# A change to a kernel

A Trainium2 kernel in Tile. Each change is traced through the code before it is run; then its result is given, and at the end why.

## The inputs

From the reference program:

~~~python
D_MODEL = 1024
BATCH = 1
SEQ = 512
DEPTH = 1
CHUNK = 64
N_META = 16
Q_BLOCK = 128
EPS = 1e-6
GLA_HEADS = 4
GLA_DK = 64
GLA_DV = 128
GLA_GATE_RANK = 16
GLA_TAU = 16.0
GLA_QK = GLA_HEADS * GLA_DK
GLA_VW = GLA_HEADS * GLA_DV
MLA_HEADS = 4
MLA_Q_RANK = 256
MLA_KV_RANK = 128
MLA_NOPE = 128
MLA_ROPE = 64
MLA_V = 128
MLA_OUT = MLA_HEADS * MLA_V
ROPE_BASE = 10000.0
D_MIX = GLA_VW + MLA_OUT
IN_WIDTHS = (GLA_QK, GLA_QK, GLA_VW, GLA_VW, GLA_GATE_RANK, MLA_Q_RANK, MLA_KV_RANK, MLA_ROPE)
D_IN = sum(IN_WIDTHS)
N_GROUPS = 8
EXPERTS_PER_GROUP = 8
N_EXPERTS = N_GROUPS * EXPERTS_PER_GROUP
TOP_K = 2
D_EXPERT = 512
MOE_BLOCK = 128
HG_HEADS = 8
HG_DK = 64
HG_DV = 64
HG_WIDTH = HG_HEADS * HG_DK
CONV_WIDTH = 512
CONV_K = 3
N_BRANCH = 2
PEER_HEADS = 8
PEER_NKEYS = 128
PEER_N = PEER_NKEYS * PEER_NKEYS
PEER_QDIM = 256
PEER_HALF = PEER_QDIM // 2
PEER_TOPK = 16
PEER_BLOCK = 128
IN_SPLITS = [HG_WIDTH] * 4 + [CONV_WIDTH] * 3 + [N_BRANCH * D_MODEL]
def setup_inputs(seed=0):
    out = dict(first_inputs(seed))
    for name, value in second_inputs(seed + 1).items():
        if name != "x":
            out[name + "_2"] = value
    return out
def setup_inputs(seed=0):
    import zlib
    import numpy as np
    out = dict(_drawn_inputs(seed))
    spreads = {}
    factors = {'mla_q_norm': 4.65,
     'mla_kv_norm': 3.791,
     'router_group_b': 11.61,
     'router_expert_b': 12.656,
     'hg_lb_logits_2': 4.142,
     'hg_out_norm_g_2': 12.171,
     'norm_final_g_2': 23.859,
     'gla_b_a': 3.236,
     'gla_out_norm': 6.238,
     'ffn_norm': 3.574,
     'norm_ffn_g_2': 10.805}
    for name, (base, spread) in spreads.items():
        noise = np.random.default_rng([zlib.crc32(name.encode()), seed]).standard_normal(out[name].shape)
        drawn = base * np.exp(spread * noise) if base else spread * noise
        out[name] = __import__('jax').numpy.asarray(drawn.astype(out[name].dtype))
    for name, factor in factors.items():
        out[name] = (out[name] * factor).astype(out[name].dtype)
    return out
~~~

## The kernel

This version passes the check below. Parts that the changes do not touch are left out, as marked.

~~~python
import math
from contextlib import ExitStack
from itertools import chain
import numpy as np
import concourse.bass as bass
import concourse.tile as tile
from concourse import mybir
from concourse._compat import with_exitstack
FT = mybir.dt.float32
FR = mybir.dt.float32r
BF = mybir.dt.bfloat16
F16 = mybir.dt.float16
I32 = mybir.dt.int32
U32 = mybir.dt.uint32
I8 = mybir.dt.int8
AF = mybir.ActivationFunctionType
OP = mybir.AluOpType
AX = mybir.AxisListType
PS = bass.MemoryType.PSUM
D = 1024
T = 512
NM = 16
L = T + NM
# ... lines 24 to 31 left out
VOFF = {}
# ... lines 33 to 40 left out
def split(k, pool, src, shape, tag, bufs, tags=None):
    nc = k.nc
    th, tl = tags or (tag + "h", tag + "l")
    hi = pool.tile(shape, FR, name=tag + "h", tag=th, bufs=bufs)
    lo = pool.tile(shape, FR, name=tag + "l", tag=tl, bufs=bufs)
    nc.scalar.activation(hi, src, AF.Copy)
    nc.vector.tensor_tensor(lo, src, hi.bitcast(FT), op=OP.subtract)
    return hi, lo
def mm3(k, outs, wh, wl, xh, xl, first=True, last=True):
    nc = k.nc
    kc = wh.shape[1]
    for c in range(kc):
        for n, (w, x) in enumerate(((wh, xh), (wh, xl), (wl, xh))):
            for o, s in outs:
                nc.tensor.matmul(o, w[:, c, :], x[:, c, s], start=first and c == 0 and n == 0,
                                 stop=last and c == kc - 1 and n == 2)
def phase_a(k):
    tc, nc, I = k.tc, k.nc, k.I
    hT = k.hT
    X0 = slice(NM, L)
    halves = (slice(0, HL), slice(HL, L))
    with ExitStack() as ctx:
        sb = ctx.enter_context(tc.tile_pool(name="a_sb", bufs=1, reuse_waits="tile"))
        wk = ctx.enter_context(tc.tile_pool(name="a_wk", bufs=2, reuse_waits="tile"))
        pools = ctx.enter_context(ExitStack())
        ps = pools.enter_context(tc.tile_pool(name="a_ps", bufs=2, reuse_waits="tile", space=PS))
        def pm(n=1, parts=128):
            if n == 1:
                t = ps.tile([128, 512], FT, name="mm", tag="mm", bufs=4)
            else:
                t = ps.tile([128, 2, 512], FT, name="uu", tag="uu", bufs=2)
            return t
        gain = lambda n, c: k.vecs[:, VOFF[n] + c:VOFF[n] + c + 1]
        xg = [sb.tile([128, 8, L], FR, name=f"xg{i}", tag="big", bufs=2) for i in range(2)]
        xh, xl = xg
        rstd = sb.tile([128, L], FT, name="rstd")
# ... lines 77 to 101 left out
        sq = wk.tile([128, L], FT, name="sums", tag="t528", bufs=5)
# ... lines 103 to 116 left out
        def evac(dst, p, s=None):
# ... lines 118 to 127 left out
        def unit512(w, c0, dst, uu=False):
# ... lines 129 to 154 left out
        nc.scalar.activation(e, e, AF.Exp, scale=-1.0)
# ... lines 156 to 175 left out
            el = wk.tile([128, L], FT, name="el", tag="t528", bufs=5)
# ... lines 177 to 300 left out
        wh, wl = split(k, wk, wkv[:, :, 512:], [128, 1, 512], "w8", 2)
# ... lines 302 to 328 left out
        t = wk.tile([128, L], FT, name="ts", tag="t528", bufs=5)
# ... lines 330 to 342 left out
        scale = 192.0 ** -0.5
        def mla_scores(h, j):
            a, c = h % 2, h // 2
            rows = slice(64 * a, 64 * a + 64)
# ... lines 347 to 350 left out
            for n, (i, a0, a1) in enumerate(parts):
                nc.tensor.matmul(p[:, i, :a1 - a0], qn[:, h, q], kn[:, h, a0:a1], start=True, stop=False,
                                 skip_group_check=True)
# ... lines 354 to 356 left out
            nc.tensor.matmul(p[:, i, a1 - a0 - 64:a1 - a0], mrow, nrow, start=False, stop=True,
                             skip_group_check=True)
            np_ = len(parts)
            w_ = parts[0][2]
            src = p[:, :np_, :w_]
# ... lines 362 to 386 left out
        def gla_out(u):
            o = slice(128 * u, 128 * u + 128)
            wh, wl = (wk.tile([128, 4, 128], FR, name=f"wo{n}", tag=f"w8{n}", bufs=2) for n in "hl")
# ... lines 390 to 397 left out
        steps = [(h, j) for h in range(4) for j in range(4)]
        ahead, Ps = 2, {}
        GA, GO = {1: 3}, [2, 4, 6, 8, 10, 12, 14, 16]
        for i in range(len(steps) + ahead):
# ... lines 402 to 408 left out
            if i >= ahead:
                h, j = steps[i - ahead]
                if j == 0:
                    po = ps.tile([128, 512], FT, name="mm", tag="mm", bufs=4)
# ... lines 413 to 418 left out
        ps8 = ctx.enter_context(tc.tile_pool(name="a_ps8", bufs=1, reuse_waits="tile", space=PS))
        po = [ps8.tile([128, 512], FT, name=f"po{u}") for u in range(8)]
        for c in range(4):
            if c % 2 == 0:
                w = k.load(I["w_out"][2 + c // 2], [128, 2, 1024])
            wh, wl = split(k, wk, w[:, c % 2], [128, 1024], "w8", 2)
# ... lines 425 to 435 left out
def col_sums(k, out, xs, t0s=(0, 128, 256, 384)):
    for j, t0 in enumerate(t0s):
# ... lines 438 to 442 left out
def col_rsqrt(k, pool, v, tag, out=None):
    nc = k.nc
    tt, ts = nc.vector.tensor_tensor, nc.vector.tensor_scalar
# ... lines 446 to 448 left out
    tt(t, y, y, op=OP.mult)
    tt(t, t, v, op=OP.mult)
# ... lines 451 to 453 left out
    k.behind = a.ins, b.ins
# ... lines 455 to 459 left out
def phase_b(k):
    tc, nc, I = k.tc, k.nc, k.I
    G, E = 16, 64
    gain = lambda n, c: k.vecs[:, VOFF[n] + c:VOFF[n] + c + 1]
    hx = k.hT[:, :, NM:]
    with ExitStack() as ctx:
        sb = ctx.enter_context(tc.tile_pool(name="b_sb", bufs=1, reuse_waits="tile"))
        wk = ctx.enter_context(tc.tile_pool(name="b_wk", bufs=2, reuse_waits="tile"))
        ps = ctx.enter_context(tc.tile_pool(name="b_ps", bufs=1, reuse_waits="tile", space=PS))
        k.ring2 = (ctx.enter_context(tc.tile_pool(name="b_ring", bufs=10, reuse_waits="tile")), 10)
        def pm(tag="m", bufs=2):
            return ps.tile([128, 512], FT, name="p" + tag, tag=tag, bufs=bufs)
# ... lines 472 to 485 left out
        tt, ts, stt = nc.vector.tensor_tensor, nc.vector.tensor_scalar, nc.vector.scalar_tensor_tensor
        act = nc.scalar.activation
        gb = k.vecs[:, VOFF["ffn_norm"]:VOFF["ffn_norm"] + 8, None].to_broadcast([128, 8, 72])
        tt(wr, wr, gb, op=OP.mult)
        sums = pm("g", 1)
# ... lines 491 to 503 left out
        rstd = col_rsqrt(k, sb, v, "rs")
        u3 = [sb.tile([128, 4, D], BF, name=f"u{n}") for n in range(3)]
        def rows(c4):
# ... lines 507 to 523 left out
        gl, el = lt[:, :, 0:8], lt[:, :, 8:72]
# ... lines 525 to 527 left out
        t8 = sb.tile([128, 4, 8], FT, name="t8")
        io8 = iof[:, None, 0:8].to_broadcast([128, 4, 8])
        io64 = iof[:, None, 0:64].to_broadcast([128, 4, 64])
        nc.vector.tensor_reduce(col(0), gl, axis=AX.X, op=OP.max)
        tt(t8, gl, bc(col(0), 8), op=OP.is_equal)
        stt(t8, t8, -64.0, io8, op0=OP.mult, op1=OP.add)
        nc.vector.tensor_reduce(col(1), t8, axis=AX.X, op=OP.min)
        ts(col(1), col(1), 64.0, None, op0=OP.add)
        t9 = sb.tile([128, 4, 8], FT, name="t9")
        tt(t9, io8, bc(col(1), 8), op=OP.not_equal)
# ... lines 538 to 547 left out
        o1 = sb.tile([128, 4, 64], FT, name="o1")
# ... lines 549 to 552 left out
        tt(mask, o1, o2, op=OP.add)
# ... lines 554 to 566 left out
        behind = []
        def gather(g, place=place, late=False):
            sg = wk.tile([128, 4, 4, 32], BF, name="sg", bufs=2)
            for j in range(4):
                behind.append(tt(sg[:, j], place[:, j, 4 * g:4 * g + 4, None].to_broadcast([128, 4, 32]), io32,
                                 op=OP.is_equal).ins)
            xs = wk.tile([128, 8, 128], FT, name="xs", bufs=2)
            def part(c4):
                p = pm("x", 2)
                for c in range(4):
                    o = slice(512 * c4 + 128 * c, 512 * c4 + 128 * c + 128)
                    for j in range(4):
                        for n, u in enumerate(u3):
                            nc.tensor.matmul(p[:, 128 * c:128 * c + 128], u[:, j, o], sg[:, j],
                                             start=j == 0 and n == 0, stop=j == 3 and n == 2)
                for c in range(4):
                    act(xs[:, 4 * c4 + c], p[:, 128 * c:128 * c + 128], AF.Copy, scale=gain("ffn_norm", 4 * c4 + c))
            def finish():
                part(1)
                pa = pm("m", 2)
                for j in range(4):
                    nc.tensor.matmul(pa[:, 0:17], sg[:, j], aux[:, j, g], start=j == 0, stop=j == 3)
                ga = wk.tile([128, 4], FT, name="ga", bufs=2)
                t = wk.tile([128, 17], FT, name="gt", bufs=2)
                nc.vector.tensor_copy(t, pa[:, 0:17])
                t3 = t[:, 0:12].rearrange("p (a b) -> p a b", a=3)
                stt(t3, t3, 1.0, k.blk4[:, None, :].to_broadcast([128, 3, 4]), op0=OP.mult, op1=OP.mult,
                    accum_out=ga[:, 0:1])
                tt(ga[:, 2:4], t[:, 12:15:2], t[:, 13:16:2], op=OP.add)
                tt(ga[:, 1:2], ga[:, 3:4], t[:, 16:17], op=OP.add)
                st = flat("st", FR)
                ts(st, io1, ga[:, 2:3], None, op0=OP.is_equal)
                return ga, st
            part(0)
            return xs, finish if late else finish()
        def experts(g, nxt, after=None, which=None, early=()):
            xs, fin = nxt
# ... lines 604 to 613 left out
            ga, st = fin
# ... lines 615 to 621 left out
            ht = flat("ht").rearrange("p (a b) -> p a b", a=4)
            act(ht, p.rearrange("p (a b) -> p a b", a=4), AF.Copy)
            pd = [pm("x", 2) for _ in range(2)]
            for half in range(2):
                ws = [k.load(I["expert_down"][4 * g + e, half], [128, 2, 1024], which) for e in range(4)]
                for f in range(2):
                    for n in range(2):
                        for e in range(4):
                            s = slice(32 * e, 32 * e + 32)
                            nc.tensor.matmul(pd[n][s], ht[:, 2 * half + f, s], ws[e][:, f, 512 * n:512 * n + 512],
                                             start=half == 0 and f == 0, stop=half == 1 and f == 1,
                                             skip_group_check=True)
# ... lines 634 to 646 left out
        with tc.issue_after(behind[-1]):
# ... lines 648 to 661 left out
            rp = sb.tile([128, 3, 4], BF, name="rp")
# ... lines 663 to 686 left out
        _, vals = nc.values_load_multi_w_load_instructions(
# ... lines 688 to 698 left out
def phase_c(k):
    tc, nc, I = k.tc, k.nc, k.I
    gain = lambda n, c: k.vecs[:, VOFF[n] + c:VOFF[n] + c + 1]
    tt, ts, stt = nc.vector.tensor_tensor, nc.vector.tensor_scalar, nc.vector.scalar_tensor_tensor
    act = nc.scalar.activation
    hx = k.hT[:, :, NM:]
    with ExitStack() as ctx:
        sb = ctx.enter_context(tc.tile_pool(name="c_sb", bufs=1, reuse_waits="tile"))
        wk = ctx.enter_context(tc.tile_pool(name="c_wk", bufs=2, reuse_waits="tile"))
        ps = ctx.enter_context(tc.tile_pool(name="c_ps", bufs=1, reuse_waits="tile", space=PS))
        k.ring2 = (ctx.enter_context(tc.tile_pool(name="c_ring", bufs=2, reuse_waits="tile")), 2)
        hg = ctx.enter_context(ExitStack())
        hp = hg.enter_context(tc.tile_pool(name="c_hg", bufs=2, reuse_waits="tile"))
        def pm(tag="m", bufs=4):
            return ps.tile([128, 512], FT, name="p" + tag, tag=tag, bufs=4)
        def tmp(name, shape=(128, T), dt=FT):
            return wk.tile(list(shape), dt, name=name, tag="t", bufs=7)
        xh, xl = [sb.tile([128, 8, T], FR, name=f"xg{i}", tag="big", bufs=2) for i in range(2)]
        gg = sb.tile([128, 2, 8], FT, name="gg")
# ... lines 718 to 720 left out
        sums = [pm("h") for _ in range(2)]
# ... lines 722 to 766 left out
        pieces = {}
        def unit(name, i):
# ... lines 769 to 774 left out
            wh, wl = split(k, wk, w[:, :, o:o + 128], [128, 8, 128], "w8", 2)
# ... lines 776 to 780 left out
        for c in range(8):
            if c % 4 == 0:
                w = k.load(I["w2_v"][c // 4], [128, 4, 512])
            if c % 2 == 0:
                wh, wl = split(k, wk, w[:, c % 4:c % 4 + 2], [128, 2, 512], "w8", 2)
# ... lines 786 to 829 left out
        acc = hp.tile([128, 8, 128], FT, name="acc", bufs=1)
# ... lines 831 to 834 left out
        def hg_core(i, z):
# ... lines 836 to 867 left out
            def scores(n, kx, m, t0, d=None):
                w = lambda t: t.rearrange("p (x y) -> p x y", y=2 * m)[:, :, t0:t0 + m]
                qx = qxs[n % 2]
# ... lines 871 to 900 left out
            po = pm("h", 4)
# ... lines 902 to 925 left out
        hg.close()
        mp = ctx.enter_context(tc.tile_pool(name="c_mp", bufs=1, reuse_waits="tile"))
        ah, al, bh, bl = (mp.tile([128, 4, T], FR, name=n) for n in ("ah", "al", "bh", "bl"))
        m = mp.tile([128, 8, T], FT, name="m")
        for y, h, l in ((ya, ah, al), (yb, bh, bl)):
            for i in range(4):
                act(h[:, i], y[:, i], AF.Copy)
                tt(l[:, i], y[:, i], h[:, i].bitcast(FT), op=OP.subtract)
        def branch(name, u, h, l):
            if u % 4 == 0:
                pieces[name] = k.load(I["w2_" + name][u // 4], [128, 4, 512])
            o = 128 * (u % 4)
            wh, wl = split(k, wk, pieces[name][:, :, o:o + 128], [128, 4, 128], "w8", 2)
            p = pm("h", 4)
            mm3(k, [(p, slice(0, T))], wh, wl, h, l)
            return p
        gates = []
        for u in range(8 + 1):
            if u < 8:
                gates.append([tmp("ga"), tmp("gb")])
                for t, n in zip(gates[u], ("ga", "gb")):
                    tt(t, unit(n, u), r12[:, 0], op=OP.mult)
                    act(t, t, AF.Sigmoid)
            if u >= 1:
                v = u - 1
                ga, gb = gates[v]
                tt(m[:, v], branch("wa", v, ah, al), ga, op=OP.mult)
                tt(gb, branch("wb", v, bh, bl), gb, op=OP.mult)
                tt(m[:, v], m[:, v], gb, op=OP.add)
        mh, ml = [sb.tile([128, 8, T], FR, name=f"m{i}", tag="big", bufs=2) for i in range(2)]
        for u in range(8):
            act(mh[:, u], m[:, u], AF.Copy)
            tt(ml[:, u], m[:, u], mh[:, u].bitcast(FT), op=OP.subtract)
        sums = pm("h")
        for u in range(8):
            if u % 2 == 0:
                w = k.load(I["w2_out"][u // 2], [128, 8, 256])
            o = 128 * (u % 2)
            wh, wl = split(k, wk, w[:, :, o:o + 128], [128, 8, 128], "w8", 2)
            p = pm()
            mm3(k, [(p, slice(0, T))], wh, wl, mh, ml)
            tt(hx[:, u], hx[:, u], p, op=OP.add)
            sq = tmp("sq")
            act(sq, hx[:, u], AF.Square)
            group_sums(k, sums, u, sq)
        sq = tmp("sums")
        nc.vector.tensor_copy(sq, sums)
        pt = pm("h")
        group_cols(k, sq, pt)
        ts(k.rcol[:, 0], pt[:, 0:4], 1.0 / D, EPS, op0=OP.mult, op1=OP.add)
        k.rstd = col_rsqrt(k, sb, k.rcol[:, 0], "rd", k.rcol[:, 1])
    k.ring2 = (None, 0)
def phase_d(k):
    tc, nc, I = k.tc, k.nc, k.I
    gain = lambda n, c: k.vecs[:, VOFF[n] + c:VOFF[n] + c + 1]
# ... lines 981 to 1043 stand in the diff
            r = ep.tile([128, 128], FT, name="rep", tag="rep", bufs=2)[:, :n]
# ... lines 1045 to 1071 stand in the diff
            for o, a0, a1, nb in ((0, 0, 4, 16), (64, 4, 16, 4)):
                sh = [128, 8, a1 - a0, nb]
                tt(cand[:, :, o:o + (a1 - a0) * nb].rearrange("p h (a b) -> p h a b", b=nb),
                   tv[0][:, j, :, a0:a1, None].to_broadcast(sh), tv[1][:, j, :, None, 0:nb].to_broadcast(sh), op=OP.add)
            for h in range(8):
                top16(top[:, h], cand[:, h], pos[:, h], 112)
                if h % 3 == 2:
                    yield
            sm = ep.tile([128, 8], FT, name="sm", bufs=2)
            smb = sm[:, :, None].to_broadcast([128, 8, 16])
            nc.vector.tensor_copy(sm, top[:, :, 0])
            tt(top, top, smb, op=OP.subtract)
            act(top, top, AF.Exp)
            nc.vector.tensor_reduce(sm, top, axis=AX.X, op=OP.add)
            nc.vector.reciprocal(sm, sm)
            tt(top, top, smb, op=OP.mult)
            px = ep.tile([128, 4, 128], U32, name="px", bufs=1)
            pf = pos.rearrange("p h k -> p (h k)")
            ts(px[:, 0], pf, 4, None, op0=OP.logical_shift_right)
            ts(px[:, 1], pf, 15, None, op0=OP.bitwise_and)
            ts(px[:, 2], pf, 2, None, op0=OP.logical_shift_right)
            ts(px[:, 3], pf, 3, None, op0=OP.bitwise_and)
            pxf = ep.tile([128, 4, 128], F16, name="pxf", bufs=1)
            nc.vector.tensor_copy(pxf, px)
            ts(pxf[:, 2], pxf[:, 2], -12.0, None, op0=OP.add)
            pm64 = ep.tile([128, 128], I8, name="pm64", bufs=1)
            ts(pm64, pxf[:, 0], 3.5, None, op0=OP.is_gt)
            for n in range(2):
                nc.vector.copy_predicated(pxf[:, n], pm64, pxf[:, 2 + n])
            res = ep.tile([128, 2, 128], FT, name="res", bufs=2)
            yield
            for side in range(2):
                act(tie.rearrange("p n (h k) -> p n h k", h=8),
                    ti[side][:, j].rearrange("p h n -> p n h")[:, :, :, None].to_broadcast([128, 16, 8, 16]), AF.Copy)
                tt(eq, pxf[:, side, None, :].to_broadcast([128, 16, 128]), ion, op=OP.is_equal)
                tt(eq, eq, tie, op=OP.mult)
                for n in (8, 4, 2):
                    tt(eq[:, 0:n], eq[:, 0:n], eq[:, n:2 * n], op=OP.add)
# ... lines 1110 to 1125 stand in the diff
                act(g, p[:, 256:384], AF.Copy, scale=2.0 ** 15)
                gh = ep.tile([128, 128], F16, name="gh", bufs=1)
                nc.vector.tensor_copy(gh, g)
# ... lines 1129 to 1275 stand in the diff
                act(y[:, h[i]], out[j][i], AF.Square, accum_out=ss[:, i:i + 1])
            tt(ss[:, 2:3], ss[:, 0:1], ss[:, 1:2], op=OP.add)
            act(ss[:, 2:3], ss[:, 2:3], AF.Sqrt, scale=1.0 / D, bias=k.eps)
            nc.vector.reciprocal(ss[:, 3:4], ss[:, 2:3])
            for i, q in enumerate((nc.sync, nc.scalar)):
                stt(y[:, h[i]], out[j][i], ss[:, 3:4], gain_row[:, h[i]], op0=OP.mult, op1=OP.mult)
                q.dma_start(k.out[128 * j:128 * j + 128, h[i]], y[:, h[i]])
@with_exitstack
def body(ctx, tc, I, out):
    nc = tc.nc
    k = K()
    k.tc, k.nc, k.I, k.out = tc, nc, I, out
    cp = ctx.enter_context(tc.tile_pool(name="consts", bufs=1))
    rg = ctx.enter_context(tc.tile_pool(name="ring", bufs=RING))
    k.ring2, k.nload = (None, 0), 0
    def load(src, shape, which=None):
        three = len(src.shape) == 3
        pool, n2 = k.ring2
        k.nload += 1
        pool = rg if which == 1 or which is None and k.nload % (RING + n2) >= n2 else pool
        t = pool.tile([128, 2048], FT, name="w", tag="w")
        n = math.prod(shape[1:])
        v = t[:, :n]
        v3 = v.rearrange("p (a b) -> p a b", a=shape[1]) if len(shape) == 3 else v
# ... lines 1300 to 1306 stand in the diff
        nc.sync.dma_start(k.hT[:, 2 * i:2 * i + 2], I["h0T"][:, 2 * i:2 * i + 2])
    cst = cp.tile([128, len(CONSTS), 128], FT, name="cst")
    nc.scalar.dma_start(cst, I["consts"])
    k.ident, k.ones, k.cmask, k.before, blk4, k.ones64 = (cst[:, i] for i in range(len(CONSTS)))
    k.blk4, k.pick = blk4[:, 0:4], blk4[:, 4:5]
    k.rcol = cp.tile([128, 2, 4], FT, name="rcol")
    k.eps = cp.tile([128, 1], FT, name="eps")
    nc.gpsimd.memset(k.eps, EPS)
    phase_a(k)
    phase_b(k)
    phase_c(k)
    phase_d(k)
def _fm(w):
    kk, n = w.shape
    return w.reshape(kk // 128, 128, n).transpose(1, 0, 2)
def _pieces(w, n=256):
    return np.ascontiguousarray(np.stack([_fm(w[:, i:i + n]).reshape(128, -1) for i in range(0, w.shape[1], n)]))
def _kpieces(w, kc=2):
    n = w.shape[1]
    return np.ascontiguousarray(w.reshape(-1, kc, 128, n).transpose(0, 2, 1, 3).reshape(-1, 128, kc * n))
def layout(inp):
    g = lambda n: np.asarray(inp[n])
    A = {}
    h0 = np.concatenate([g("meta_tokens"), g("x")[0]], axis=0)
    A["h0T"] = np.ascontiguousarray(_fm(h0.T))
    cols = []
    rb = np.concatenate([g("router_group_b")[0], g("router_expert_b")[0]])
# ... lines 1334 to 1337 left out
    for n, w in _VECS:
        v = vec[n] if n in vec else g(n).reshape(-1)
        cols.append(v.reshape(w, 128).T)
    A["vecs"] = np.ascontiguousarray(np.concatenate(cols, axis=1))
    idx = np.arange(128)
    con = {"ident": np.eye(128), "ones": np.ones((128, 128)),
           "before": idx[:, None] < idx[None, :],
           "blk4": np.where(idx[None, :] < 4, idx[:, None] // 32 == idx[None, :], idx[:, None] % 32 == 0),
           "ones64": idx[:, None] // 64 == idx[None, :] // 64,
           "chunk_causal": (idx[:, None] // 64 == idx[None, :] // 64) & (idx[:, None] <= idx[None, :])}
    A["consts"] = np.ascontiguousarray(np.stack([con[n].astype(np.float32) for n in CONSTS], axis=1))
    inv = np.float32(10000.0) ** (-np.arange(0, 64, 2, dtype=np.float32) / np.float32(64))
    ang = np.arange(L, dtype=np.float32)[:, None] * inv[None, :]
    c, s = np.cos(ang).T, np.sin(ang).T
    A["rope"] = np.ascontiguousarray(
        np.stack([np.concatenate([c, c, c, c]), np.concatenate([-s, s, -s, s])], axis=1).astype(np.float32))
    w = g("w_in")[0]
    q, kk, v, r, al, ql, kvl, kr = np.split(w, np.cumsum([256, 256, 512, 512, 16, 256, 128]), axis=1)
    flat = lambda a: np.ascontiguousarray(_fm(a).reshape(128, -1))
    A["w_in0"] = flat(np.concatenate([kvl, kr, al], axis=1))
# ... lines 1358 to 1363 left out
    sw = np.concatenate([ro[:, :, 32:], ro[:, :, :32]], axis=2)
    A["w_qb"] = flat(np.concatenate([nope.reshape(256, 512), ro.reshape(256, 256), sw.reshape(256, 256)], axis=1))
# ... lines 1366 to 1375 left out
    A["level_masks"] = np.ascontiguousarray(np.stack(
        [(s_ == t_)[:, 0::2], ((s_ == t_) | (s_ + 1 == t_))[:, 1::2]]
        + [((s_ // (2 * m) == t_ // (2 * m)) & (s_ % (2 * m) < m))[:, idx % (2 * m) >= m] for m in LEVELS[1:]],
        axis=1).astype(np.float32))
# ... lines 1380 to 1400 left out
    arrays, I = {}, {}
    for n, a in layout(inputs).items():
        arrays["in_" + n] = a
        I[n] = nc.dram_tensor("in_" + n, a.shape, mybir.dt.from_np(a.dtype), kind="ExternalInput").ap()
# ... lines 1405 to 1409 left out
~~~

## The check

Each version is built for the chip and then run in the instruction-level simulator with its race detector on. The run must end, and the outputs must be finite and agree with the reference within bounds. A version can fail by a data race, a semaphore race, a deadlock, NaN or inf, wrong values, a read of memory that it has not written, or a refusal by the build. The simulator fills memory that was never written with NaN and refuses most reads of bytes that still belong to an earlier tile. Tile gives a tile its slot at its first write; tiles of one tag take their slots in the order in which the code first writes them, while other ready work may be reordered; a deadlock over slots is found when the kernel is built.

## Change 1, to the kernel above

~~~diff
--- before.py
+++ after.py
@@ -981,63 +981,48 @@
     tt, ts, stt = nc.vector.tensor_tensor, nc.vector.tensor_scalar, nc.vector.scalar_tensor_tensor
     act = nc.scalar.activation
     hx = k.hT[:, :, NM:]
-    NJ, JG, TB, ND, NB = 128, 4, 32, 384, 3
-    NG = ND // TB
-    JS, G0, U0, RT, NG2 = 72, 20, 30, 2, 122
+    NJ, JG, TB, ND, NS = 128, 4, 32, 256, 2
+    NG, N0 = ND // TB, 128 * NS
+    JR, JA = 56, 28
+    JL = NJ - JR
+    RT, GU = 3, 3
     with ExitStack() as ctx:
         dr = ctx.enter_context(tc.tile_pool(name="d_dram", bufs=1, space=bass.MemoryType.DRAM))
         sb = ctx.enter_context(tc.tile_pool(name="d_sb", bufs=1, reuse_waits="tile"))
-        wk = ctx.enter_context(tc.tile_pool(name="d_wk", bufs=2, reuse_waits="tile"))
         pg = ctx.enter_context(tc.tile_pool(name="d_pg", bufs=2, reuse_waits="tile", space=PS))
         early = ctx.enter_context(ExitStack())
         ep = early.enter_context(tc.tile_pool(name="d_ep", bufs=1, reuse_waits="tile"))
         ps = early.enter_context(tc.tile_pool(name="d_ps", bufs=1, reuse_waits="tile", space=PS))
         def pm(tag="a", bufs=3):
             return (pg if tag == "g" else ps).tile([128, 512], FT, name="p" + tag, tag=tag, bufs=bufs)
-        def tmp(name, n=T):
-            return wk.tile([128, T], FT, name=name, tag="t", bufs=5)[:, :n]
-        ek = ep.tile([128, 3584], FT, name="ek", tag="gs", bufs=2)
-        keys = ek[:, 0:2048].rearrange("p (a b) -> p a b", a=16)
-        tv = [ek[:, 2048 + 512 * i:2560 + 512 * i].rearrange("p (j h k) -> p j h k", j=4, h=8) for i in range(2)]
-        ti = [ek[:, 3072 + 256 * i:3328 + 256 * i].bitcast(F16).rearrange("p (j h k) -> p j h k", j=4, h=8)
-              for i in range(2)]
-        el = ep.tile([128, 4096], FT, name="el", tag="gs", bufs=2)
-        f16s = lambda o: el[:, o:o + 1024].bitcast(F16).rearrange("p (n k) -> p n k", n=16)
-        tie, eq, ion = f16s(0), f16s(1024), f16s(2048)
-        cand = el[:, 3072:3968].rearrange("p (h c) -> p h c", h=8)
-        nc.scalar.dma_start(keys, I["peer_keys"])
+        tv = [ep.tile([128, 4, 8, 16], FT, name=f"tv{i}") for i in range(2)]
+        ti = [ep.tile([128, 4, 8, 16], F16, name=f"ti{i}") for i in range(2)]
+        tie, eq, ion = (ep.tile([128, 16, 128], F16, name=n) for n in ("tie", "eq", "ion"))
+        cand = ep.tile([128, 8, 112], FT, name="cand")
         nc.gpsimd.iota(ion, pattern=[[1, 16], [0, 128]], base=0, channel_multiplier=0,
                        allow_small_or_imprecise_dtypes=True)
         io = ep.tile([128, 128], F16, name="io")
         nc.gpsimd.iota(io, pattern=[[1, 128]], base=0, channel_multiplier=0, allow_small_or_imprecise_dtypes=True)
         rstd = pm("g", 2)
         col_rows(k, rstd, k.rstd)
-        xh, xl = [sb.tile([128, 8, T], FR, name=f"xg{i}") for i in range(2)]
-        ht = sb.tile([128, D], FT, name="ht")
-        xs = []
-        for c4 in range(2):
-            p = pm("o")
-            for c in range(4 * c4, 4 * c4 + 4):
-                u = tmp("u")
-                with tc.issue_after(xs[c - 2] if c > 1 else k.behind[1]):
-                    stt(u, hx[:, c], gain("norm_ffn_g_2", c), rstd, op0=OP.mult, op1=OP.mult)
-                act(xh[:, c], u, AF.Copy)
-                xs.append(tt(xl[:, c], u, xh[:, c].bitcast(FT), op=OP.subtract).ins)
-                nc.tensor.transpose(p[:, 128 * (c % 4):128 * (c % 4) + 128], u[:, ND:], k.ident)
-            act(ht[:, 512 * c4:512 * c4 + 512], p, AF.Copy)
-        gdr = dr.tile([NG, 128, NJ, TB], FT, name="gdr")
-        stage = {}
-        pieces = {}
-        def u_chunk(j, dst):
-            if j % 2 == 0:
-                pieces["u"] = k.load(I["peer_u"][j // 2], [128, 2, 1024])
-            w = pieces["u"][:, j % 2].rearrange("p (a b) -> p a b", a=8)
-            with tc.high_priority(100):
-                wh, wl = split(k, wk, w, [128, 8, 128], "w8", 3)
-            pace[0] = wh[:, 0, 0:1].bitcast(FT)
-            p = pm() if j < JS else pm("g", 2)
-            mm3(k, [(p[:, :ND], slice(0, ND))], wh, wl, xh, xl)
-            act(dst, p[:, :ND], AF.Gelu)
+        x = sb.tile([128, 8, T], FT, name="x")
+        ht = [sb.tile([128, D], FT, name=f"ht{j}") for j in range(NS)]
+        for c in range(8):
+            stt(x[:, c], hx[:, c], gain("norm_ffn_g_2", c), rstd, op0=OP.mult, op1=OP.mult)
+        hdr = dr.tile([128, 8, T], FT, name="hdr")
+        nc.scalar.dma_start(hdr, hx)
+        k.free_h()
+        qx = ExitStack()
+        qp = qx.enter_context(tc.tile_pool(name="d_qp", bufs=1, reuse_waits="tile", side="right"))
+        keys = qp.tile([128, 16, 128], FT, name="keys")
+        nc.scalar.dma_start(keys, I["peer_keys"])
+        scores = qp.tile([128, 16, 2, 128], FT, name="scores")
+        def rows_of(j):
+            for c4 in range(2):
+                p = pm("o", 3)
+                for c in range(4):
+                    nc.tensor.transpose(p[:, 128 * c:128 * c + 128], x[:, 4 * c4 + c, 128 * j:128 * j + 128], k.ident)
+                act(ht[j][:, 512 * c4:512 * c4 + 512], p, AF.Copy)
         def top16(vals, src, idx, n):
             nc.vector.max(vals[:, 0:8], src)
             nc.vector.max_index(idx[:, 0:8], vals[:, 0:8], src)
@@ -1045,27 +1030,29 @@
             nc.vector.match_replace(r, vals[:, 0:8], src, -3.0e38)
             nc.vector.max(vals[:, 8:16], r)
             nc.vector.max_index(idx[:, 8:16], vals[:, 8:16], r)
-        ia = sb.tile([128, 128], I32, name="ia")
-        gg = sb.tile([128, 128], FT, name="gg")
-        hk = ep.tile([128, 4, ND], FT, name="hk")
+        def best(side, h, j, src):
+            ix = ep.tile([128, 2, 16], U32, name="ix", bufs=2)
+            for i in range(2):
+                top16(tv[side][:, j + i, h], src[:, 128 * i:128 * i + 128], ix[:, i], 128)
+            nc.vector.tensor_copy(ti[side][:, j:j + 2, h], ix)
         def first(h):
             w = k.load(I["peer_wq"][h], [128, 8, 256])
             for side in range(2):
-                with tc.issue_after(k.behind[0]), \
-                        tc.issue_after(k.behind[1] if h + side == 0 else xs[7 - 3 * (h == 0)]):
-                    wh, wl = split(k, wk, w[:, :, 128 * side:128 * side + 128], [128, 8, 128], "w8", 3)
                 p = pm()
-                mm3(k, [(p, slice(0, T))], wh, wl, xh, xl)
-                q = tmp("q")
+                for c in range(8):
+                    nc.tensor.matmul(p, w[:, c, 128 * side:128 * side + 128], x[:, c], start=c == 0, stop=c == 7)
+                q = ep.tile([128, T], FT, name="q", bufs=3)
                 act(q, p, AF.Copy)
-                p = pm("o")
+                p = pm("o", 3)
                 for j in range(4):
                     o = slice(128 * j, 128 * j + 128)
                     nc.tensor.matmul(p[:, o], q[:, o], keys[:, 2 * h + side], start=True, stop=True)
-                ix = ep.tile([128, 4, 16], U32, name="ix", bufs=2)
-                for j in range(4):
-                    top16(tv[side][:, j, h], p[:, 128 * j:128 * j + 128], ix[:, j], 128)
-                nc.vector.tensor_copy(ti[side][:, :, h], ix)
+                best(side, h, 0, p)
+                act(scores[:, 2 * h + side], p[:, 256:].rearrange("p (a b) -> p a b", a=2), AF.Copy)
+        ia = [sb.tile([128, 128], I32, name=f"ia{j}") for j in range(NS)]
+        iat = [sb.tile([128, 128], I32, name=f"iat{j}") for j in range(NS)]
+        gg = [sb.tile([128, 128], FT, name=f"gg{j}") for j in range(NS)]
+        hk = ep.tile([128, 4, ND], FT, name="hk")
         def second(j):
             top = ep.tile([128, 8, 16], FT, name="top", bufs=2)
             pos = ep.tile([128, 8, 16], U32, name="pos", bufs=2)
@@ -1110,16 +1097,18 @@
                 tt(res[:, side], eq[:, 0], eq[:, 1], op=OP.add)
                 yield
             gt = top.rearrange("p h k -> p (h k)")
-            if j == NB:
-                nc.vector.tensor_copy(gg, gt)
+            p = pm("o", 3)
+            if j < NS:
+                nc.vector.tensor_copy(gg[j], gt)
                 n = ep.tile([128, 128], FT, name="nn", bufs=1)
                 stt(n, res[:, 0], 128.0, res[:, 1], op0=OP.mult, op1=OP.add)
-                nc.vector.tensor_copy(ia, n)
+                nc.vector.tensor_copy(ia[j], n)
+                nc.tensor.transpose(p[:, 0:128], n, k.ident)
+                act(iat[j], p[:, 0:128], AF.Copy)
             else:
-                p = pm("o")
-                for n, x in enumerate((res[:, 0], res[:, 1], gt)):
-                    nc.tensor.transpose(p[:, 128 * n:128 * n + 128], x, k.ident)
-                o = slice(128 * j, 128 * j + 128)
+                for n, y in enumerate((res[:, 0], res[:, 1], gt)):
+                    nc.tensor.transpose(p[:, 128 * n:128 * n + 128], y, k.ident)
+                o = slice(128 * (j - NS), 128 * (j - NS) + 128)
                 for n in range(2):
                     act(hk[:, n, o], p[:, 128 * n:128 * n + 128], AF.Copy)
                 g = ep.tile([128, 128], FT, name="g15", bufs=1)
@@ -1129,147 +1118,170 @@
                 nc.vector.tensor_copy(hk[:, 2, o], gh)
                 tt(hk[:, 3, o], g, gh, op=OP.subtract)
             yield
-        def gates():
+        gdr = dr.tile([NG, 128, JL, TB], FT, name="gdr")
+        def gates(ge):
             for tb in range(NG):
-                gs = ep.tile([128, NJ, TB], FT, name="gs", tag="gs", bufs=2)
-                for t8 in range(TB // 8):
-                    for t4 in range(2):
-                        p = pm("g", 2)
-                        o1, oh, ol = (ep.tile([128, 4, 128], F16, name=f"o{n}", bufs=3) for n in range(3))
-                        for i in range(4):
-                            t = tb * TB + 8 * t8 + 4 * t4 + i
-                            c = lambda n: hk[:, n, t:t + 1]
-                            ts(o1[:, i], io, c(0), None, op0=OP.is_equal)
-                            ts(oh[:, i], io, c(1), c(2), op0=OP.is_equal, op1=OP.mult)
-                            ts(ol[:, i], io, c(1), c(3), op0=OP.is_equal, op1=OP.mult)
-                            for n, o in enumerate((oh, ol)):
-                                nc.tensor.matmul(p[:, 128 * i:128 * i + 128], o1[:, i], o[:, i],
-                                                 start=n == 0, stop=n == 1)
-                        act(gs[:, :, 8 * t8 + 4 * t4:8 * t8 + 4 * t4 + 4].rearrange("p j t -> p t j"),
-                            p.rearrange("p (t j) -> p t j", t=4), AF.Copy, scale=2.0 ** -15)
-                    yield
+                gs = ep.tile([128, JL, TB], FT, name="gs", bufs=1)
+                for t4 in range(TB // 4):
+                    t0 = tb * TB + 4 * t4
+                    p = pm("g", 2)
+                    o1, oh, ol = (ep.tile([128, 4, 128], F16, name=f"o{n}", bufs=2) for n in range(3))
+                    for i in range(4):
+                        c = lambda n: hk[:, n, t0 + i:t0 + i + 1]
+                        ts(o1[:, i], io, c(0), None, op0=OP.is_equal)
+                        ts(oh[:, i], io, c(1), c(2), op0=OP.is_equal, op1=OP.mult)
+                        ts(ol[:, i], io, c(1), c(3), op0=OP.is_equal, op1=OP.mult)
+                        for n, o in enumerate((oh, ol)):
+                            nc.tensor.matmul(p[:, 128 * i:128 * i + 128], o1[:, i], o[:, i], start=n == 0, stop=n == 1)
+                    p3 = p.rearrange("p (t j) -> p t j", t=4)
+                    act(gs[:, :, 4 * t4:4 * t4 + 4].rearrange("p j t -> p t j"), p3[:, :, JR:], AF.Copy,
+                        scale=2.0 ** -15)
+                    for i, j0 in ((0, 0), (1, JA)):
+                        g = ge[i][:, :, t0:t0 + 4].rearrange("p j t -> p t j")
+                        stt(g, p3[:, :, j0:j0 + g.shape[2]], 2.0 ** -15, g, op0=OP.mult, op1=OP.mult)
+                    if t4 % 2:
+                        yield
                 nc.scalar.dma_start(gdr[tb], gs)
-        pace = [None]
-        out = {}
-        def residual(po, j, alone=False):
+        pieces = {}
+        def u_chunk(j, dst):
+            if j % 2 == 0:
+                pieces["u"] = k.load(I["peer_u"][j // 2], [128, 2, 1024])
+            w = pieces["u"][:, j % 2].rearrange("p (a b) -> p a b", a=8)
+            p = pm("g", 2) if j >= JR else pm()
             for c in range(8):
-                nc.tensor.matmul(po[c // 4][:, 128 * (c % 4):128 * (c % 4) + 128], hx[:, c, 128 * j:128 * j + 128],
-                                 k.ident, start=alone, stop=alone, skip_group_check=True)
-        def paced_rows():
-            r = sb.tile([128, D], FT, name="rows", bufs=4)
-            nc.gpsimd.tensor_copy(r[:, 0:1], pace[0])
+                nc.tensor.matmul(p[:, :ND], w[:, c], x[:, c, N0:], start=c == 0, stop=c == 7)
+            act(dst, p[:, :ND], AF.Gelu)
+        out, rp = {}, [None]
+        def residual(po, j):
+            for c in range(8):
+                nc.tensor.matmul(po[c // 4][:, 128 * (c % 4):128 * (c % 4) + 128], hres[0][:, c, 128 * j:128 * j + 128],
+                                 k.ident, start=False, stop=False, skip_group_check=True)
+        hres = [None]
+        def gather(rows, idx):
+            pool, bufs = rp[0]
+            r = pool.tile([128, D], FT, name="rows", bufs=bufs)
+            nc.gpsimd.indirect_dma_start(out=r, out_offset=None, in_=rows,
+                                         in_offset=bass.IndirectOffsetOnAxis(ap=idx, axis=0))
             return r
-        dots = sb.tile([128, 128], FT, name="dots")
-        def gather(rows, n):
-            r = paced_rows()
-            nc.gpsimd.indirect_dma_start(out=r, out_offset=None, in_=rows,
-                                         in_offset=bass.IndirectOffsetOnAxis(ap=ia[:, n:n + 1], axis=0))
-            return r
-        def gathered_u():
+        def gathered_u(j):
+            dots = sb.tile([128, 128], FT, name=f"dots{j}")
             for n in range(128):
-                r = gather(I["peer_u_rows"], n)
-                stt(r, r, 1.0, ht, op0=OP.mult, op1=OP.mult, accum_out=dots[:, n:n + 1])
+                r = gather(I["peer_u_rows"], ia[j][:, n:n + 1])
+                stt(r, r, 1.0, ht[j], op0=OP.mult, op1=OP.mult, accum_out=dots[:, n:n + 1])
                 yield
             act(dots, dots, AF.Gelu)
-            tt(dots, dots, gg, op=OP.mult)
-        def gathered_v():
-            acc = sb.tile([128, D], FT, name="acc")
-            po = [pm("g", 2) for _ in range(2)]
-            residual(po, NB, True)
-            for n in range(128):
-                r = gather(I["peer_v"], n)
-                if n == 0:
-                    for i in range(2):
-                        o = slice(512 * i, 512 * i + 512)
-                        stt(acc[:, o], r[:, o], dots[:, 0:1], po[i], op0=OP.mult, op1=OP.add)
-                else:
-                    stt(acc, r, dots[:, n:n + 1], acc, op0=OP.mult, op1=OP.add)
-                yield
-            out[NB] = acc[:, 0:512], acc[:, 512:1024]
+            tt(gg[j], dots, gg[j], op=OP.mult)
+        def gathered_v(j, z, po):
+            p = pm("g", 2)
+            nc.tensor.transpose(p[:, 0:128], gg[j], k.ident)
+            act(z.rearrange("p (g y) -> p g y", g=4)[:, :, 0::33], p[:, 0:128].rearrange("p (g r) -> p g r", g=4), AF.Copy)
+            held = []
+            def add(r, rows):
+                for i in range(2):
+                    for g in range(4):
+                        o = 1024 * g + 32 * r
+                        nc.tensor.matmul(po[i][32 * g:32 * g + 32], z[:, o:o + 32], rows[g][:, 512 * i:512 * i + 512],
+                                         start=r == 0, stop=r == 31, skip_group_check=True)
+            for r in range(32):
+                rows = []
+                for g in range(4):
+                    rows.append(gather(I["peer_v"], iat[j][:, 32 * g + r:32 * g + r + 1]))
+                    yield
+                add(r, rows)
+                if r == 0:
+                    residual(po, j)
         def pull(g, n):
             for _ in range(n):
                 if next(g, 0) == 0:
                     return False
             return True
-        def routing():
-            for j in (NB, 0, 1, 2):
+        def routing(ge):
+            for h in range(8):
+                for side in range(2):
+                    best(side, h, 2, scores[:, 2 * h + side].rearrange("p a b -> p (a b)"))
+                yield
+            for j in (2, 3):
                 yield from second(j)
-            yield from gates()
+            yield from gates(ge)
         for h in range(8):
             first(h)
-        rt, ga = routing(), chain(gathered_u(), gathered_v())
-        for n in range(JS):
-            if n % JG == 0:
-                st = stage[n // JG] = dr.tile([128, JG, ND], FT, name=f"st{n // JG}")
-            ge = tmp("ge", ND)
-            u_chunk(n, ge)
-            nc.scalar.dma_start(st[:, n % JG], ge)
-            if n >= G0:
-                pull(ga, (n - G0 + 1) * U0 // (JS - G0) - (n - G0) * U0 // (JS - G0))
+            if h < NS:
+                rows_of(h)
+        for j in range(NS):
+            for _ in second(j):
+                pass
+        rp[0] = sb, 5
+        qx.close()
+        gp = ctx.enter_context(tc.tile_pool(name="d_ge", bufs=1, reuse_waits="tile", side="right"))
+        ge = [gp.tile([128, n, ND], FT, name=f"ge{i}") for i, n in enumerate((JA, JR - JA))]
+        rt, ga = routing(ge), chain(*(gathered_u(j) for j in range(NS)))
+        taken = [0]
+        def some(n):
+            taken[0] += n
+            pull(ga, n)
+        for n in range(JR):
+            u_chunk(n, ge[n // JA][:, n % JA])
             pull(rt, RT)
+            some(GU)
         while pull(rt, 1):
-            pass
+            some(1)
         early.close()
         lp = ctx.enter_context(tc.tile_pool(name="d_lp", bufs=2, reuse_waits="tile"))
         po = ctx.enter_context(tc.tile_pool(name="d_po", bufs=1, reuse_waits="tile", space=PS))
-        for j in range(NB):
+        for j in range(NS, 4):
             out[j] = [po.tile([128, 512], FT, name=f"o{j}{i}") for i in range(2)]
-        ng, nf = NJ // JG, (NJ - JS) // JG
-        order = sorted(range(ng), key=lambda g: (g - JS // JG + 0.1) / nf if g >= JS // JG else (g + 0.9) / (ng - nf))
-        pairs = [(g, JG * g + j) for g in order for j in range(0, JG, 2)]
-        g4s, gls, ges = {}, {}, {}
+        hres[0] = lp.tile([128, 8, T], FT, name="hres", bufs=1)
+        nc.scalar.dma_start(hres[0], hdr)
+        z = lp.tile([128, 4096], FT, name="z", bufs=1)
+        nc.gpsimd.memset(z, 0.0)
+        def sums():
+            for j in range(NS):
+                p = [po.tile([128, 512], FT, name=f"os{i}", tag=f"os{i}") for i in range(2)]
+                yield from gathered_v(j, z, p)
+                if j < NS - 1:
+                    y = lp.tile([128, D], FT, name="y0", bufs=1)
+                    for i in range(2):
+                        act(y[:, 512 * i:512 * i + 512], p[i], AF.Copy)
+                    out[j] = y[:, 0:512], y[:, 512:1024]
+                else:
+                    out[j] = p
+        ng, nl = NJ // JG, JL // JG
+        order = sorted(range(ng), key=lambda g: (g - JR // JG + 0.1) / nl if g >= JR // JG else (g + 0.9) / (ng - nl))
+        ns = [JG * g + j for g in order for j in range(JG)]
+        g4, gl = [None], {}
         def ahead(i):
-            if i < len(pairs):
-                g, n2 = pairs[i]
-                if n2 % JG == 0:
-                    g4s[g] = lp.tile([128, NG, JG, TB], FT, name="g4", bufs=2)
-                    nc.scalar.dma_start(g4s[g], gdr[:, :, JG * g:JG * g + JG].rearrange("b p j t -> p b j t"))
-                    if g in stage:
-                        gls[g] = lp.tile([128, JG, ND], FT, name="gl", bufs=2)
-                        nc.scalar.dma_start(gls[g], stage[g])
-                if g not in stage:
-                    for n in (n2, n2 + 1):
-                        ges[n] = lp.tile([128, ND], FT, name="ge", bufs=4)
-                        u_chunk(n, ges[n])
-        def add(steps):
-            for t, n, wh, wl, vh, vl in steps:
-                o = slice(128 * t, 128 * t + 128)
-                for a, b in ((wh, vh), (wh, vl), (wl, vh)):
-                    for i in range(2):
-                        nc.tensor.matmul(out[t][i], a[:, o], b[:, 512 * i:512 * i + 512],
-                                         start=n == 0 and a is wh and b is vh, stop=n == NJ - 1 and a is wl,
-                                         skip_group_check=True)
-                if n == 0:
-                    residual(out[t], t)
-        ahead(0)
-        left = 256 - U0
-        for i, (g, n2) in enumerate(pairs):
-            ahead(i + 1)
-            vp = k.load(I["peer_v"].rearrange("(a j) d -> a j d", j=NJ)[:, n2:n2 + 2], [128, 2, 1024])
-            ops = []
-            for j in range(2):
-                n = n2 + j
-                vh, vl = split(k, lp, vp[:, j], [128, D], "v", 2)
-                W = tmp("W", ND)
-                b = lambda t: t.rearrange("p (a b) -> p a b", b=TB)
-                ge = gls[g][:, n % JG] if g in stage else ges.pop(n)
-                tt(b(W), g4s[g][:, :, n % JG], b(ge), op=OP.mult)
-                wh, wl = split(k, lp, W, [128, ND], "w", 6)
-                pace[0] = vh[:, 0:1].bitcast(FT)
-                x = (2 * i + j, wh, wl, vh, vl)
-                if i + 1 < len(pairs):
-                    add([(t, *x) for t in range(NB)])
-                else:
-                    ops.append(x)
-                m = 2 * i + j
-                pull(ga, min(left, (m + 1) * left // NG2) - min(left, m * left // NG2))
-            add([(t, *x) for t in range(NB) for x in ops])
-        while pull(ga, 1):
+            if i < NJ and ns[i] >= JR:
+                n = ns[i]
+                if n % JG == 0:
+                    g4[0] = lp.tile([128, NG, JG, TB], FT, name="g4", bufs=2)
+                    nc.scalar.dma_start(g4[0], gdr[:, :, n - JR:n - JR + JG].rearrange("b p j t -> p b j t"))
+                w = gl[n] = lp.tile([128, ND], FT, name="gl", bufs=4)
+                u_chunk(n, w)
+                b = w.rearrange("p (a b) -> p a b", b=TB)
+                tt(b, b, g4[0][:, :, n % JG], op=OP.mult)
+        rows_left = chain(ga, sums())
+        left = 128 * NS * 2 - min(128 * NS, taken[0])
+        AH = 2
+        for i in range(AH):
+            ahead(i)
+        for i, n in enumerate(ns):
+            ahead(i + AH)
+            if i % 2 == 0:
+                vp = k.load(I["peer_v"].rearrange("(a j) d -> a j d", j=NJ)[:, n:n + 2], [128, 2, 1024])
+            w = gl.pop(n) if n >= JR else ge[n // JA][:, n % JA]
+            for t in range(ND // 128):
+                for c in range(2):
+                    nc.tensor.matmul(out[NS + t][c], w[:, 128 * t:128 * t + 128], vp[:, i % 2, 512 * c:512 * c + 512],
+                                     start=i == 0, stop=i == NJ - 1, skip_group_check=True)
+                if i == 0:
+                    residual(out[NS + t], NS + t)
+            pull(rows_left, (i + 1) * left // NJ - i * left // NJ)
+        while pull(rows_left, 1):
             pass
-        gain_row = sb.tile([128, D], FT, name="ht")
+        gain_row = sb.tile([128, D], FT, name="ht0")
         nc.scalar.dma_start(gain_row, I["final_gain"])
-        for j in [NB] + list(range(NB)):
-            y = sb.tile([128, D], FT, name="rows", bufs=4)
+        for j in range(4):
+            y = sb.tile([128, D], FT, name="rows", bufs=5)
             ss = lp.tile([128, 4], FT, name="ss", bufs=4)
             h = [slice(512 * i, 512 * i + 512) for i in range(2)]
             for i in range(2):
@@ -1300,7 +1312,9 @@
         nc.sync.dma_start(v3 if three else v, src)
         return v3
     k.load = load
-    k.hT = cp.tile([128, 8, L], FT, name="hT")
+    hp = ctx.enter_context(ExitStack())
+    k.free_h = hp.close
+    k.hT = hp.enter_context(tc.tile_pool(name="h", bufs=1, side="right", reuse_waits="tile")).tile([128, 8, L], FT, name="hT")
     k.vecs = cp.tile([128, NV], FT, name="vecs")
     nc.scalar.dma_start(k.vecs, I["vecs"])
     for i in range(4):
~~~

### Trace

1. The diff, hunk by hunk.
 - Constants: `ND` 384→256, `NS = 2`, `JR, JA = 56, 28`, `JL = 72`, `RT, GU = 3, 3`, `NG = 8`, `N0 = 256`.
 - Pools: `wk` goes. `tv`, `ti`, `tie`, `eq`, `ion`, `cand` become own tiles of `ep`. `x` is plain FT. `hx` is saved to DRAM `hdr` and `hT` freed. `qp` on the right side holds `keys` and `scores`.
 - `best`/`first`: tiles 0 and 1 are ranked at once, tiles 2 and 3 later from `scores`.
 - `second`: tiles 0 and 1 give `ia`, `iat`, `gg`; tiles 2 and 3 give `hk`.
 - `gates(ge)`: the first 56 columns are multiplied into `ge` in place, the other 72 go to `gdr`.
 - `gathered_v`: TensorE sums through `z` into PSUM tags `os0`, `os1`.
 - Main loop: `u_chunk` writes into `ge`; the late loop uses `g4`, `gl`, `hres`.
 - `body`: `hT` moves to a right-side pool.

2. SBUF space, early part. New `sb`: `x` 16384, two `ht` 8192, eight 512-byte tiles 4096, five `rows` 20480, in all 49152 bytes. `ep` comes to about 57.8 KB, with `gs` at 72·32·4 = 9216. `ge` is 56·256·4 = 57344. The sum is about 164 KB. The old version had `sb` about 59 KB, `wk` about 35 KB, `ep` about 58 KB and `hT` 16896 live throughout, about 169 KB. The new total is smaller, so space raises no objection here. The late part also shrinks: `hres` 16384, `z` 16384, `g4` 8192, `gl` 4096 and `y0` 4096 stand against the old split buffers.

3. PSUM banks. Early: `g` 2, `a` 3, `o` 3, eight in all. Late: `g` 2, four `o{j}{i}`, `os0` and `os1`, eight in all. That fits exactly the eight banks per partition that the Trainium skill's PSUM page gives.

4. Does anything read `hT` after `k.free_h()`? `x` and `hdr` are issued before it. `residual` now reads `hres[0]`, loaded by `nc.scalar.dma_start(hres[0], hdr)`. No later line uses `hx`, so this closes.

5. Is the `z` diagonal right? `[:, :, 0::33]` over 1024 gives 32 positions, 33·31 = 1023 being the last. Slice `o = 1024 * g + 32 * r` of width 32 holds position 33r at its column r, and every other column is zero from the memset. So output partition 32g+r gets gates of token 32g+r times rows from `iat[j][:, 32 * g + r...]`, which are that token's 128 slots. `start=r == 0` clears one bank × one quadrant per g, as the skill's PSUM page states for trn2, so the four groups do not clear each other. `residual` is emitted after `add(0, ...)`, once every column has been overwritten. Correct.

6. Rows ring. `gathered_v` holds four `rows` tiles before `add` uses them, and `bufs=5`. `gathered_u` needs one at a time. The fifth gather can start, and the next waits for `add`, which is already emitted by then. No cycle appears.

7. `iat`: `n` is at most 16383, exact in fp32; the transpose goes to PSUM and `act(iat[j], p[:, 0:128], AF.Copy)` writes int32 in SBUF. ScalarE may read PSUM. Legal.

8. Gates into `ge`: the deciding lines are `g = ge[i][:, :, t0:t0 + 4]...` and `stt(g, p3[:, :, j0:j0 + g.shape[2]], 2.0 ** -15, g, op0=OP.mult, op1=OP.mult)`. For i=0 the `stt` reads all 28 columns of `ge[0]`, for i=1 all 28 of `ge[1]`. Who has written those before the first such read? Only `u_chunk(n, ge[n // JA][:, n % JA])` writes them, one column per trip of `for n in range(JR)`.

9. Yields counted by hand. `routing` yields once per h in its `best` loop: 8. `second(j)` yields at h = 2 and h = 5 (2), after `res` (1), once per side (2) and at the end (1): 6. Two calls give 12. So 20 yields precede `gates`. `gates` yields at odd `t4`, 4 per `tb`, 32 in all. The whole routing is 52 yields.

10. Pulls counted. `pull(rt, RT)` makes 3 `next` calls per trip; a yielded None is not equal to 0, so none stops it. Trip n=0 does pulls 1–3, n=5 does 16–18, n=6 does 19–21. Pull 21 resumes after the end of `second(3)` and enters `gates`, running `t4` 0 and 1 with `tb` 0.

11. State at that moment: `u_chunk` has been traced for n = 0..6, so `ge[0]` columns 0..6 are written. Columns 7..27 of `ge[0]` and all of `ge[1]` are unwritten; `ge[1]` gets its first write only at n=28. The `stt` for i=0 reads columns 7..27 and the one for i=1 reads the whole tile slice. Routing ends at about n=17, long before n=55.

12. Could the scheduler move the later `u_chunk` writes ahead? Dependencies follow the order in which the code issues accesses: the `act(dst, ...)` of n=7 comes after the `stt` and overwrites bytes it read and wrote, so it waits behind it. Nothing initialises `ge` either: the only memset in this part is on `z`. The suspicion stands, on every schedule.

13. What lies in those bytes? `gp` is on the right side, where `hT` and then `keys` and `scores` lived. The bytes are either never written or still those of an earlier tile, and a read of the latter is refused. Had the run gone on, later `u_chunk` writes would also replace gated columns by ungated ones, giving wrong values.

14. Late loop, briefly. `ahead(i + AH)` fills `gl[n]` two trips before its use, with four `gl` buffers. `vp` is loaded at even i, where `n` is even because `ns` is made of groups of four. `g4[0]` is reloaded at `n % JG == 0`. These close.

15. Weighing: space, banks, the diagonal sum and the saved residual hold. The one certain fault is the gate multiplication, which reaches `ge` at n=6 with 49 of 56 columns unwritten. It is met in the early part, before any wrong value could be compared. The forecast is a read of memory not yet written, or still another tile's; NaN is the nearest alternative name for it.

Verdict before the run: it reads memory that it has not written, or goes out of bounds (chance of passing: 4 in 100).

### Result

The version read memory that it had not written, or went out of bounds.

~~~text
RuntimeError: Attempt to read data for sbuf tensor ge0_16254 (id: 1765) accessed memory that's potentially conflicting with
  - bh_14307 (line 928, id: 1512)
  - bl_14308 (line 928, id: 1513)
  - m_14309 (line 929, id: 1514)
~~~

## Trying a fix

Steps 8 to 11 found this fault. The refused read is of `ge0_16254`, and its unwritten columns still belong to `bh`, `bl` (line 928) and `m` (line 929) of phase C, not to the tiles that step 13 named. The gates must follow all 56 `u_chunk` writes.

~~~diff
--- before.py
+++ after.py
@@ -1203,5 +1203,4 @@
             for j in (2, 3):
                 yield from second(j)
-            yield from gates(ge)
         for h in range(8):
             first(h)
@@ -1224,4 +1223,5 @@
             pull(rt, RT)
             some(GU)
+        rt = chain(rt, gates(ge))
         while pull(rt, 1):
             some(1)
~~~

Every column of `ge[0]` and `ge[1]` is written before the first gating `stt`, and none is written again. The 32 yields of `gates` bring `taken` from 168 to 200, so `left` is 312: 56 first-half gathers and 256 second-half ones. No tile or bank is added. The untried risks are the late loop, with `z`, `hres` and the `rows` ring, and `scores` read after `qx.close()`; the failing run already passed those reads. Chance of passing: 85 in 100.

The patched version passed the check.

The pass confirms that gating after the 56 `u_chunk` writes cures the fault; it was not run on a chip. `taken`, 200, and `left`, 312, follow from the code. In "none is written again" the `stt` itself rewrites each gated column. In the code's order the patch no longer interleaves `gates` with `u_chunk`, though only the in-place `stt` needs to come after the writes; the 72 columns that go to `gdr` do not.

## Why change 1 failed

The rule, that most reads of bytes which still belong to an earlier tile are refused, comes from the stated check. Before the change `gates` gated nothing in place: it stored its results only in `gs` and `gdr`, and the late loop multiplied each finished activation into a fresh `W`.

A chip would be harmed too, by the code's own order (not run): unfilled columns would be multiplied, then overwritten ungated for the tokens already processed.

The trace in hindsight. The forecast was right. Steps 8 to 11 decided it, and their counts hold: 20 yields before `gates`, 52 in all, pull 21 at n=6, 49 of 56 columns unfilled, routing over at n=17.
Step 11 is false in "`ge[1]` gets its first write only at n=28": the `stt` itself writes `ge[1]` at n=6; n=28 is the first `u_chunk` write.
Step 13 is incomplete in "where `hT` and then `keys` and `scores` lived": `hT` takes 16896 bytes and `keys` with `scores` 24576, against 57344 for `ge`, which therefore reaches further down. The result settles that step's doubt between never-written bytes and an earlier tile's. The overwriting of gated columns, also in step 13, is absent from the patched version, where no `u_chunk` write to `ge` follows the gates.

To carry over. When a consumer that updates a whole buffer in place sits in a generator pulled during the loop that fills that buffer, count the yields before it and compare the trip at which it starts with the trip that writes the last column.
